# A change to a kernel

A Trainium2 kernel in raw Bass. Each change is traced through the code before it is run; then its result is given, and at the end why.

## The inputs

From the reference program:

~~~python
D_MODEL = 2048
BATCH = 1
SEQ = 256
DEPTH = 2
N_MIXERS = 2
NORM_EPS = 1e-6
ATT_HEADS = 16
ATT_HEAD_DIM = D_MODEL // ATT_HEADS
ATT_WIDTH = ATT_HEADS * ATT_HEAD_DIM
MOBA_BLOCK = 256
MOBA_TOPK = 3
MOBA_QCHUNK = 16
ROPE_THETA = 10000.0
MLSTM_HEADS = 8
MLSTM_V_WIDTH = 2 * D_MODEL
MLSTM_V_DIM = MLSTM_V_WIDTH // MLSTM_HEADS
MLSTM_QK_DIM = MLSTM_V_DIM // 2
MLSTM_QK_WIDTH = MLSTM_HEADS * MLSTM_QK_DIM
MLSTM_CONV = 4
MLSTM_CHUNK = 64
MLSTM_IN_WIDTH = 2 * MLSTM_QK_WIDTH + 3 * MLSTM_V_WIDTH + 2 * MLSTM_HEADS
kernel_name = "hybrid_moba_mlstm_adaln"
_drawn_inputs = setup_inputs
def setup_inputs(seed: int = 0) -> dict:
    key = jax.random.key(seed)
    ks = jax.random.split(key, 16)
    d = D_MODEL
    n_att = (DEPTH + 1) // 2
    n_ml = DEPTH // 2
    nrm = jax.random.normal
    x = nrm(ks[0], (BATCH, SEQ, d), jnp.float32)
    c = nrm(ks[1], (BATCH, d), jnp.float32)
    norm_w = 1.0 + 0.02 * nrm(ks[2], (DEPTH, d), jnp.float32)
    ada_w = nrm(ks[3], (DEPTH, d, 3 * d), jnp.float32) * d ** -0.5
    ada_b = 0.02 * nrm(ks[4], (DEPTH, 3 * d), jnp.float32)
    att_w_in = nrm(ks[5], (n_att, d, 4 * ATT_WIDTH), jnp.float32) * d ** -0.5
    att_q_norm = 1.0 + 0.02 * nrm(ks[6], (n_att, ATT_HEAD_DIM), jnp.float32)
    att_k_norm = 1.0 + 0.02 * nrm(ks[7], (n_att, ATT_HEAD_DIM), jnp.float32)
    att_w_out = nrm(ks[8], (n_att, ATT_WIDTH, d), jnp.float32) * ATT_WIDTH ** -0.5
    mlstm_w_in = nrm(ks[9], (n_ml, d, MLSTM_IN_WIDTH), jnp.float32) * d ** -0.5
    i_bias = 0.1 * nrm(ks[10], (n_ml, MLSTM_HEADS), jnp.float32)
    f_bias = 3.0 + 3.0 * jax.random.uniform(ks[11], (n_ml, MLSTM_HEADS), jnp.float32)
    mlstm_gate_b = jnp.concatenate([i_bias, f_bias], axis=-1)
    mlstm_conv_w = nrm(ks[12], (n_ml, MLSTM_CONV, 2 * MLSTM_QK_WIDTH), jnp.float32) * MLSTM_CONV ** -0.5
    mlstm_norm_w = 1.0 + 0.02 * nrm(ks[13], (n_ml, MLSTM_V_WIDTH), jnp.float32)
    mlstm_w_out = nrm(ks[14], (n_ml, MLSTM_V_WIDTH, d), jnp.float32) * MLSTM_V_WIDTH ** -0.5
    return {"x": x, "c": c, "norm_w": norm_w, "ada_w": ada_w, "ada_b": ada_b,
            "att_w_in": att_w_in, "att_q_norm": att_q_norm, "att_k_norm": att_k_norm,
            "att_w_out": att_w_out, "mlstm_w_in": mlstm_w_in, "mlstm_gate_b": mlstm_gate_b,
            "mlstm_conv_w": mlstm_conv_w, "mlstm_norm_w": mlstm_norm_w, "mlstm_w_out": mlstm_w_out}
def setup_inputs(seed=0):
    import zlib
    import numpy as np
    out = dict(_drawn_inputs(seed))
    spreads = {}
    factors = {'norm_w': 6.063, 'att_q_norm': 8.0, 'att_k_norm': 8.0, 'mlstm_norm_w': 8.0}
    for name, (base, spread) in spreads.items():
        noise = np.random.default_rng([zlib.crc32(name.encode()), seed]).standard_normal(out[name].shape)
        drawn = base * np.exp(spread * noise) if base else spread * noise
        out[name] = __import__('jax').numpy.asarray(drawn.astype(out[name].dtype))
    for name, factor in factors.items():
        out[name] = (out[name] * factor).astype(out[name].dtype)
    return out
~~~

## The kernel

This version passes the check below. Parts that the changes do not touch are left out, as marked.

~~~python
from contextlib import ExitStack
import concourse.bass as bass
from concourse import mybir
ALU = mybir.AluOpType
ACT = mybir.ActivationFunctionType
AX = mybir.AxisListType
F32 = mybir.dt.float32
F32R = mybir.dt.float32r
BF16 = mybir.dt.bfloat16
P = 128
D = 2048
SEQ = 256
NT = SEQ // P
KT = D // P
# ... lines 15 to 19 left out
QK1 = H1 * DK
VW1 = H1 * DV
TAPS = 4
# ... lines 23 to 25 left out
NC = 512
KG = 2
UNIT = KT // KG
BODY = 5 * UNIT
# ... lines 30 to 35 stand in the diff
    return [(u, g, r) for r in places]
BLOCKS0 = [
    [(Q_, 0, 0), (K_, 0, 0)] + unit0(Z_, 0, (0, 1)) + [(Q_, 0, 1)] + unit0(Z_, 1, (0, 1)) + [(K_, 0, 1)]
    + unit0(Z_, 2, (0, 1)) + [(V_, 0, 0), (V_, 0, 1)] + unit0(V_, 1, (0, 1)),
# ... lines 40 to 47 left out
GROUP0 = [0, START, START + 3 * UNIT, START + 7 * UNIT]
LAST0 = GROUP0[G0 - 1] + BODY
def order0():
    out = [g for b in BLOCKS0 for g in b]
    for g in range(1, G0):
        out += [(u, g, r) for u in ((Q_, K_), (Q_, K_, V_), (Q_, K_, V_, Z_))[g - 1] for r in range(UNIT)]
        out += [(O_, g - 1, r) for r in range(UNIT)]
    return out + [(O_, G0 - 1, r) for r in range(UNIT)]
# ... lines 56 to 65 left out
def build(nc, x, c, norm_w, ada_w, ada_b, att_w_in, att_q_norm, att_k_norm, att_w_out,
# ... lines 67 to 71 left out
    ada = [ada_w[l].rearrange("(t p) (s n) -> p t s n", p=P, n=D) for l in range(2)]
# ... lines 73 to 75 left out
    ctx = ExitStack()
    with ctx:
        def sb(name, shape, dt=F32):
            return ctx.enter_context(nc.sbuf_tensor(name, shape, dt))
        raw = sb("raw", [P, LEAD, KG * NC])
        w_hi = sb("w_hi", [P, LEAD, KG * NC], F32R)
# ... lines 82 to 87 stand in the diff
        ada_raw = sb("ada_raw", [P, ADA_SLOTS, 2, NC])
        ada_acc = sb("ada_acc", [P, 2, 2, NC])
        ada_bias = sb("ada_bias", [P, 2, NC])
        gate = sb("gate", [P, D])
        scale_c = sb("scale_c", [P, 2, KT])
        shift_c = sb("shift_c", [P, 2, KT])
# ... lines 94 to 102 left out
        norm_c = sb("norm_c", [P, 2 * KT])
        vnorm_c = sb("vnorm_c", [P, VW1 // P])
        conv_c = sb("conv_c", [P, 2 * QK1 // P, TAPS])
        with ExitStack() as layer0_only:
            rope_a, rope_b = (layer0_only.enter_context(nc.sbuf_tensor(n, [P, 2, NT, HD], F32))
                              for n in ("rope_a", "rope_b"))
        v1_lo = sb("v1_lo", [P, NT, NC], F32R)
# ... lines 110 to 113 left out
        a_dram = nc.dram_tensor("a_scratch", (H1, SEQ), F32, kind="Internal").ap()
        stat = sb("stat", [P, 112])
        with ExitStack() as shared_space:
            work = shared_space.enter_context(nc.sbuf_tensor("work", [P, 9728 + 4 * (SEQ + 3)], F32))
        sb("work_cv", [P, 1024])
        v1_hi = sb("v1_hi", [P, NT, NC], F32R)
        sb("work_gates", [P, 5888 - 2048])
        pT1_hi = sb("pT1_hi", [P, 3 * P], F32R)
        sb("work_decays", [P, 9344 - 6272])
        pT1_lo = sb("pT1_lo", [P, 3 * P], F32R)
        sb("work_rest", [P, 4 * (SEQ + 3)])
        def part(a, n, pat=None, **kw):
# ... lines 126 to 132 stand in the diff
        rows_n = work[0:2 * KT, 9088:9216]
        rows_v = work[0:VW1 // P, 9216:9344]
        h_full = part(4096, 1024, "p (b n) -> p b n", b=2)
        qk_in = part(0, 2048, "p (s t h d) -> p s t h d", s=2, t=NT, h=HG)
        qkT = part(0, 2048, "p (h s t) -> p h s t", h=HG, s=2)
        rot = part(2048, 2048, "p (s t h d) -> p s t h d", s=2, t=NT, h=HG)
        pT0 = part(2048, 1536, "p (h n) -> p h n", h=HG)
        swapped = part(4096, 1024, "p (t h d) -> p t h d", t=NT, h=HG)
        v0 = part(5120, 1024, "p (t n) -> p t n", t=NT)
        p0 = part(7168, 1536, "p (h n) -> p h n", h=HG)
        dump0 = part(7168, 1024, "p (t h d) -> p t h d", t=NT, h=HG)
        y0 = part(8704, 1024, "p (t n) -> p t n", t=NT)
        z_work = part(6144, 1024, "p (t n) -> p t n", t=NT)
        z0 = [z_work, gate[:, 0:NT * NC].rearrange("p (t n) -> p t n", t=NT),
              gate[:, NT * NC:2 * NT * NC].rearrange("p (t n) -> p t n", t=NT), z_work]
        v_pad = part(9728, 1024, "p (t n) -> p t n", t=NT)
        v_of = [v0, v_pad, v0, v0]
        parts = [z0[0], z0[1], z0[2], v_pad]
        xnT = stream[:].rearrange("p t n -> p (t n)").rearrange("p (k s) -> p k s", s=SEQ)
        cv = part(0, 1024, "p (j t) -> p j t", j=4)
        o1 = part(2048, 1024, "p (t n) -> p t n", t=NT)
        z1 = part(3072, 1024, "p (t n) -> p t n", t=NT)
        y1 = part(4096, 1024, "p (t n) -> p t n", t=NT)
        decay = part(5120, 384)
        p1 = part(5504, 384)
        a_bc = part(6272, H1 * 384, "p (h n) -> p h n", h=H1)
        qk_tok = y1
        qk_pad = part(9728, 4 * (SEQ + 3), "p (j t) -> p j t", j=4)
        i_row = work[0:H1, 2048:2304]
        f_row = work[0:H1, 2304:2560]
        e_row = work[0:H1, 2560:2816]
        log_f = work[0:H1, 2816:3072]
        cum_f = work[0:H1, 3072:3328]
        a_row = work[0:H1, 3328:3584]
        m_row = work[0:H1, 3584:3840]
        m_tot = work[0:H1, 3840:4096]
        ident = const[:, C_ID:C_ID + P]
        tri = const[:, C_TRI:C_TRI + SEQ]
# ... lines 171 to 184 left out
        coef1 = stat[:, 92:94]
        neg_m = sb("neg_m", [P, NT, H1])
        floor_m = sb("floor_m", [P, NT, H1])
# ... lines 188 to 193 stand in the diff
        neg_m_flat = neg_m[:].rearrange("p t h -> p (t h)")
        floor_flat = floor_m[:]
        both = [ctx.enter_context(nc.psum_tensor(f"proj{a}", [P, NT, NC], F32)) for a in range(2)]
        mixes = [ctx.enter_context(nc.psum_tensor(f"mix{a}", [P, 2, NC], F32)) for a in range(2)]
        proj = [[both[a][:, t, :] for t in range(NT)] for a in range(2)]
        mix = [mixes[i // 2][:, i % 2, :] for i in range(4)]
        def sem(name):
            return ctx.enter_context(nc.semaphore(name))
        consts_in, rows_in, norms_in, gates_in = (sem(n) for n in (
            "consts_in", "rows_in", "norms_in", "gates_in"))
        x_in, x_again, ones_set, rows_turned = (sem(n) for n in (
            "x_in", "x_again", "ones_set", "rows_turned"))
        cond_ready, rows_out, masks_ready, rope_table = (sem(n) for n in (
            "cond_ready", "rows_out", "masks_ready", "rope_table"))
        pad_zeroed, half_set, hi_ready, lo_ready = (sem(n) for n in (
            "pad_zeroed", "half_set", "hi_ready", "lo_ready"))
        granule_used, ada_tile, ada_bias_in, ada_summed = (sem(n) for n in (
            "granule_used", "ada_tile", "ada_bias_in", "ada_summed"))
        gate_out, mod_out, bias_zeroed, in_evac = (sem(n) for n in (
            "gate_out", "mod_out", "bias_zeroed", "in_evac"))
        out_part, out_evac, xsq_ready, xss_ready = (sem(n) for n in (
            "out_part", "out_evac", "xsq_ready", "xss_ready"))
        xrs_step, xn_act, xn_dve, ht_done = (sem(n) for n in (
            "xrs_step", "xn_act", "xn_dve", "ht_done"))
        h_act, h_ready, rope_part, rope_done = (sem(n) for n in (
            "h_act", "h_ready", "rope_part", "rope_done"))
        qk_rs_step, qkt_done, qkT_ready, s0_done = (sem(n) for n in (
            "qk_rs_step", "qkt_done", "qkT_ready", "s0_done"))
        max_step, p0_ready, inv0_ready, pt0_done = (sem(n) for n in (
            "max_step", "p0_ready", "inv0_ready", "pt0_done"))
        pT0_ready, pv0_done, y_done, yt_done = (sem(n) for n in (
            "pT0_ready", "pv0_done", "y_done", "yt_done"))
        y_hi_ready, y_lo_ready, gate_hi_ready, gate_lo_ready = (sem(n) for n in (
            "y_hi_ready", "y_lo_ready", "gate_hi_ready", "gate_lo_ready"))
        gates_done, g_step, g_act, gate_zeroed = (sem(n) for n in (
            "gates_done", "g_step", "g_act", "gate_zeroed"))
        row_step, a_stored, a_in, bc_masked = (sem(n) for n in (
            "row_step", "a_stored", "a_in", "bc_masked"))
        m_done, mask_step = (sem(n) for n in ("m_done", "mask_step"))
        neg_m_ready, floor_ready, conv_step, qk1_ready = (sem(n) for n in (
            "neg_m_ready", "floor_ready", "conv_step", "qk1_ready"))
        s1_done, d1_ready, p1_ready, den_step = (sem(n) for n in (
            "s1_done", "d1_ready", "p1_ready", "den_step"))
        pt1_done, pT1_ready, pv1_done, sq1_ready = (sem(n) for n in (
            "pt1_done", "pT1_ready", "pv1_done", "sq1_ready"))
        coef_step, y_part, x1_step, x1_chunk = (sem(n) for n in (
            "coef_step", "y_part", "x1_step", "x1_chunk"))
        stored, stream_zeroed, gate_summed = (sem(n) for n in (
            "stored", "stream_zeroed", "gate_summed"))
        xnT_act, z_copied, z_added, z_ready, xsq_dve, h_full_ready, x1_sum = (sem(n) for n in (
            "xnT_act", "z_copied", "z_added", "z_ready", "xsq_dve", "h_full_ready", "x1_sum"))
# ... lines 245 to 253 stand in the diff
        def number(it, c):
            return it * BODY + c
        def two_loads(n):
            later = n - NG0 - HEAD
            return NG0 <= n < NG0 + UNIT or 0 <= later < (H1 - 1) * BODY and later % BODY < UNIT
        def fills(it, c):
# ... lines 260 to 262 left out
            body = range(NG0 + HEAD, NG0 + HEAD + UNIT)
            return it * (BODY // LEAD + sum(n % LEAD == c % LEAD for n in body)) + sum(1 + two_loads(n) for n in same)
        MOD, GATE = 0, 1
        ADA_LATE = 4 * KT
        ADA_GATE0 = ADA_LATE + 4 * KT
        ADA_GATE1 = ADA_GATE0 + 2 * KT
        SUM_AFTER = {10: 1, 21: 2, 36: 3}
        SUM_MOD1 = {70: 4, 87: 5, 95: 6, 110: 7}
        Z_COPIES = ((0, 3), (1, 6), (2, 9), (3, 13))
# ... lines 272 to 278 stand in the diff
            at = {}
            spans = ((-LEAD, 14, KT), (9, 2, 5), (11, 10, 11), (21, 2, 5), (23, 13, 11), (40, 103, 6 * KT))
            n = KT
# ... lines 282 to 312 left out
        def load_raw(sp, it, c, src):
            wait(sp, lo_ready, number(it, c) - LEAD + 1)
            sp.dma_start(raw[:, c % LEAD, :].rearrange("p (t n) -> p t n", t=KG), src
                         ).then_inc(raw_in[c % LEAD], 16)
        def load0(sp, c):
# ... lines 318 to 320 left out
            else:
                load_raw(sp, 0, c, w_in0[:, KG * r:KG * r + KG, u * D + g * NC:u * D + (g + 1) * NC])
        def load_in1(sp, h, it, c, i):
            u, t0 = i // UNIT, KG * (i % UNIT)
            if u == 0:
                wait(sp, lo_ready, number(it, c) - LEAD + 1)
                dst = raw[:, c % LEAD, :].rearrange("p (t j n) -> p t j n", t=KG, j=2)
                for j in range(2):
                    sp.dma_start(dst[:, :, j, :], w_in1[:, t0:t0 + KG, bass.ds(h * DK + j * QK1, DK)]
                                 ).then_inc(raw_in[c % LEAD], 16)
            else:
                load_raw(sp, it, c, w_in1[:, t0:t0 + KG, bass.ds(2 * QK1 + (u - 1) * VW1 + h * DV, NC)])
# ... lines 333 to 338 stand in the diff
            else:
                kind, layer, b = GATE, (n - ADA_GATE0) // (2 * KT), (n - ADA_GATE0) // KT % 2
            cols = [slice(0, 2), slice(b * NC, (b + 1) * NC)] if kind == MOD else \
                [slice(2, 3), slice(b * 2 * NC, (b + 1) * 2 * NC)]
            if n % KT == 0:
# ... lines 344 to 354 stand in the diff
                    load_in1(sp, it + 1, it, NG0 + HEAD + i, i)
                else:
                    load_out(sp, w_out1, it, it, NG0 + HEAD + i, i - HEAD)
                for a in at.get(i - LEAD, []):
                    load_ada(sp, ADA_GATE1 + KT + a)
        def sp_program(sp):
            sp.dma_start(rows_c, c[0].rearrange("(t p) -> t p", p=P)).then_inc(c_in, 16)
            sp.dma_start(const[:], consts[:, 0:C_COS]).then_inc(consts_in, 16)
            sp.dma_start(rows_n, norm_w.rearrange("l (t p) -> (l t) p", p=P)).then_inc(c_in, 16)
# ... lines 364 to 374 stand in the diff
                    load_ada(sp, n)
                if i == 20:
                    sp.dma_start(trig, consts[:, C_COS:C_ALL].rearrange("p (s t d) -> p s t d", s=2, t=NT)
# ... lines 378 to 380 left out
                if i == START:
# ... lines 382 to 385 left out
                    sp.dma_start(gate_w[:], w_in1[:, :, 2 * QK1 + 3 * VW1:]).then_inc(gates_in, 16)
                if i == X_AGAIN:
                    sp.wait_ge(ada_tile, ADA_GATE1)
                    for q in range(CHUNKS):
                        sp.dma_start(ada_raw[:, q], x_v[:, :, q * NC:(q + 1) * NC]).then_inc(x_again, 16)
# ... lines 391 to 401 left out
            for q in range(UNIT):
                load_out(sp, w_out1, H1 - 1, 0, base + q, q)
            for q in range(CHUNKS):
                sp.wait_ge(out_evac, 2 + CHUNKS * (G0 + H1 - 1) + q + 1)
                sp.dma_start(out_v[:, :, q * NC:(q + 1) * NC], stream[:, :, q * NC:(q + 1) * NC]
                             ).then_inc(stored, 16)
            sp.wait_ge(stored, 16 * CHUNKS)
        def hi(act, it, c):
            act.wait_ge(raw_in[c % LEAD], fills(it, c) * 16)
            wait(act, granule_used, number(it, c) - LEAD + 1)
            act.activation(w_hi[:, c % LEAD, :], raw[:, c % LEAD, :], ACT.Copy).then_inc(hi_ready, 1)
        def squares(act, layer, q):
            if layer == 0:
# ... lines 415 to 417 left out
            for t in range(1 if layer and q == CHUNKS - 1 else NT):
                act.activation(xn[:, t, q * NC:(q + 1) * NC], stream[:, t, q * NC:(q + 1) * NC],
                               ACT.Square, scale=float(D) ** -0.5, accum_out=xsq[:, t, q:q + 1]
                               ).then_inc(xsq_ready, 1)
        def norm_act(act, layer):
            act.wait_ge(xrs_step, layer + 1)
            for q in range(CHUNKS):
                if layer == 1 and q > 1:
                    h_make(act, 1, 2 * (q - 2))
                    h_make(act, 1, 2 * (q - 2) + 1)
                act.activation(xn[:, 0, q * NC:(q + 1) * NC], stream[:, 0, q * NC:(q + 1) * NC],
                               ACT.Copy, scale=xrs[:, 0:1]).then_inc(xn_act, 1)
        def turn_bank(layer, q):
            return mix[q % 4] if layer or q < 4 else proj[q // 2 % 2][q % 2]
        def xnT_evac(act, q):
# ... lines 433 to 446 stand in the diff
                act.wait_ge(ht_done, UNIT + q + 1)
            else:
                act.wait_ge(xnT_act, q + 1)
            wait(act, h_ready, UNIT * layer + q - 1)
            for k in range(2):
                kt = 2 * q + k
# ... lines 453 to 459 stand in the diff
                               scale=scale_c[:, layer, kt:kt + 1],
                               bias=shift_c[:, layer, kt:kt + 1]).then_inc(h_act, 1)
        def z_copy(act, j, c):
            act.wait_ge(granule_used, c + 1)
            act.activation(parts[j], mixes[1][:], ACT.Copy).then_inc(z_copied, 1)
# ... lines 465 to 468 left out
        def q_evac(act, g, c):
            wait(act, s0_done, g)
            qk_evac(act, g, 0, c)
        def qk_evac(act, g, u, c):
            act.wait_ge(granule_used, c + 1)
            ps = pair0(u, g, UNIT - 1)
            act.activation(qk_in[:, u].rearrange("p t h d -> p t (h d)"), ps[:], ACT.Copy)
            wait(act, in_evac, in0(g, u) - 1)
# ... lines 477 to 482 left out
        def vz_evac(act, g, u, c, dst, func=ACT.Copy):
            act.wait_ge(granule_used, c + 1)
            act.activation(dst, pair0(u, g, UNIT - 1)[:], func).then_inc(in_evac, 1)
        def copy_evac(act, u, end, dst, func=ACT.Copy):
            act.wait_ge(granule_used, end)
            act.activation(dst, both[u % 2][:], func).then_inc(in_evac, 1)
        def qkT_evac(act, g):
            act.wait_ge(qkt_done, g + 1)
            for i in range(2):
                op = act.activation(qkT[:, 2 * i:2 * i + 2].rearrange("p h s t -> p h (s t)"), mixes[i][:], ACT.Copy)
            op.then_inc(qkT_ready, 1)
        def exp0(act, g):
            act.wait_ge(max_step, 2 * g + 2)
            for h in range(HG):
                for t in range(NT):
                    a, b = (0, P) if t == 0 else (P, 3 * P)
                    i = t * HG + h
                    op = act.activation(p0[:, h, a:b], mix[h][:, a:b], ACT.Exp, scale=q_scale[:, i:i + 1],
                                        bias=neg_max[:, i:i + 1], accum_out=row_sum[:, i:i + 1])
# ... lines 502 to 507 left out
        def y_hi_act(act, n, scales=None, y_hi=y_hi[:]):
# ... lines 509 to 511 left out
            else:
                for f in range(4):
                    op = act.activation(y_hi[:, f, :], mix[2 + f // 2][:, (f % 2) * SEQ:(f % 2 + 1) * SEQ], ACT.Copy,
                                        scale=vnorm_c[:, bass.ds(scales * 4 + f, 1)])
# ... lines 516 to 520 left out
        def qk_copy(act, h, end):
            act.wait_ge(granule_used, end)
            act.activation(qk_tok, both[0][:], ACT.Copy).then_inc(in_evac, 1)
# ... lines 524 to 531 left out
        def decay1(act, h):
# ... lines 533 to 535 left out
            for t in range(NT):
                a, b = (0, P) if t == 0 else (P, 3 * P)
                op = act.activation(decay[:, a:b], a_bc_flat[:, bass.ds(h * 384 + a, b - a)], ACT.Exp,
                                    bias=neg_m_flat[:, bass.ds(h + t * H1, 1)])
            op.then_inc(d1_ready, 1)
        def pT1_evac(act, h):
            act.wait_ge(pt1_done, h + 1)
            act.activation(pT1_hi[:], mix[1][:, 0:3 * P], ACT.Copy).then_inc(pT1_hi_ready, 1)
        def v1_evac(act, h, end):
            act.wait_ge(granule_used, end)
            act.activation(v1_hi[:], both[1][:], ACT.Copy).then_inc(v1_hi_ready, 1)
# ... lines 547 to 570 left out
        def merged(*tables):
            out = {}
            for t in tables:
                for i, tasks in t.items():
# ... lines 575 to 578 left out
        def act_program(act):
            act.wait_ge(consts_in, 16)
            act.activation(mask_b[:], const[:, C_MASK:C_MASK + P], ACT.Copy)
            act.activation(ident_b[:], ident, ACT.Copy).then_inc(masks_ready, 1)
            act.wait_ge(rows_turned, 1)
            act.activation(cond[:], proj[1][0][:, 0:KT], ACT.Silu).then_inc(cond_ready, 1)
            for q in range(CHUNKS):
                squares(act, 0, q)
            norm_act(act, 0)
# ... lines 588 to 595 stand in the diff
                 54: [lambda: exp0(act, 0)], 58: [lambda: pT0_evac(act, 0)], 60: [lambda: z_silu(act)],
                 65: [lambda: y_hi_act(act, 0)], 68: [lambda: gates_hi(act)]},
                *[{GROUP0[g] + 7: [lambda g=g: q_evac(act, g, GROUP0[g] + 7)],
                   GROUP0[g] + 15: [lambda g=g: qk_evac(act, g, 1, GROUP0[g] + 15)],
# ... lines 600 to 611 left out
            for q in range(4, UNIT):
                h_make(act, 1, q)
# ... lines 614 to 628 left out
                act_group1(act, H1 - 1, it, NG0 + HEAD)))
            run(act, hi, 0, NG0 + HEAD + (H1 - 1) * BODY, UNIT - LEAD, {})
        def lo(dve, it, c):
            dve.wait_ge(hi_ready, number(it, c) + 1)
# ... lines 633 to 641 stand in the diff
            else:
                if n >= ADA_GATE1:
                    dve.wait_ge(gate_summed, 2 * ((n - ADA_GATE1) // KT + 1))
                else:
                    wait(dve, ada_summed, n // KT - 1)
                dve.wait_ge(ada_bias_in, (n // KT + 1) * 16)
                other = ada_bias[:].rearrange(flat)
            dve.scalar_tensor_tensor(out=sum_, in0=w, scalar=cond[:, t:t + 1], in1=other,
                                     op0=ALU.mult, op1=ALU.add).then_inc(ada_tile, 1)
        def mod_evac(dve, bank, k, layer, b):
            dve.wait_ge(ada_summed, k + 1)
            at = slice(b * 4 + layer * KT, b * 4 + layer * KT + 4)
            dve.tensor_copy(shift_flat[:, at], mix[bank][:, 0:4])
            dve.scalar_tensor_tensor(out=scale_flat[:, at], in0=mix[bank][:, 4:8], scalar=1.0, in1=norm_c[:, at],
                                     op0=ALU.add, op1=ALU.mult).then_inc(mod_out, 1)
        def z_add(dve, j, c, sem_, value):
            dve.wait_ge(granule_used, c + 1)
            dve.wait_ge(sem_, value)
            dve.tensor_tensor(parts[j], pair0(*ORDER0[c])[:], parts[j], ALU.add).then_inc(z_added, 1)
        def norm_sum(dve, layer):
            dve.wait_ge(xsq_ready, NT * CHUNKS * (layer + 1) - layer)
            if layer:
                dve.wait_ge(xsq_dve, 1)
            dve.wait_ge(half_set, 1)
            dve.tensor_reduce(xss, xsq, AX.X, ALU.add).then_inc(xss_ready, 1)
        def norm_scale(dve, layer):
            dve.wait_ge(xrs_step, layer + 1)
            for q in range(CHUNKS):
                if layer == 1 and q > 1:
                    h_rest(dve, 1, 2 * (q - 2))
                    h_rest(dve, 1, 2 * (q - 2) + 1)
# ... lines 673 to 687 stand in the diff
        def rope_tables(dve):
            dve.wait_ge(norms_in, 48)
            half = HD // 2
            for i in range(2):
                for t in range(NT):
                    dve.tensor_tensor(rope_a[:, i, t, :], trig[:, 0, t, :], qk_norm[:, i, :], ALU.mult)
                    dve.tensor_tensor(rope_b[:, i, t, 0:half], trig[:, 1, t, 0:half], qk_norm[:, i, half:HD], ALU.mult)
                    op = dve.tensor_tensor(rope_b[:, i, t, half:HD], trig[:, 1, t, half:HD], qk_norm[:, i, 0:half],
                                           ALU.mult)
            op.then_inc(rope_table, 1)
        def rope(dve, g, u):
            half = HD // 2
            dve.wait_ge(in_evac, in0(g, u))
            wait(dve, rope_done, 2 * g + u)
            if u == 0:
                wait(dve, pv0_done, g)
            src, dst = qk_in[:, u], rot[:, u]
            a = rope_a[:, u].rearrange("p t (o d) -> p t o d", o=1)
            b = rope_b[:, u].rearrange("p t (o d) -> p t o d", o=1)
            dve.tensor_tensor(dst, src, a.to_broadcast([P, NT, HG, HD]), ALU.mult)
            dve.tensor_tensor(swapped[:, :, :, 0:half], src[:, :, :, half:HD],
                              b[:, :, :, 0:half].to_broadcast([P, NT, HG, half]), ALU.mult)
            op = dve.tensor_tensor(swapped[:, :, :, half:HD], src[:, :, :, 0:half],
                                   b[:, :, :, half:HD].to_broadcast([P, NT, HG, half]), ALU.mult)
            op.then_inc(rope_part, 1)
            dve.wait_ge(rope_part, 3 * g + 1 + u)
            flat = "p t h d -> p (t h d)"
            op = dve.tensor_tensor(dst.rearrange(flat), dst.rearrange(flat), swapped.rearrange(flat), ALU.add)
# ... lines 716 to 723 left out
        def max0(dve, g):
# ... lines 725 to 729 left out
            dve.tensor_scalar(q_scale, qk_rs[:, 0:8], SCALE0, None, ALU.mult).then_inc(max_step, 1)
            dve.wait_ge(max_step, 2 * g + 1)
            dve.scalar_tensor_tensor(out=neg_max, in0=row_max, scalar=-1.0, in1=q_scale,
                                     op0=ALU.mult, op1=ALU.mult).then_inc(max_step, 1)
# ... lines 734 to 751 left out
        def y_lo_dve(dve, n, scales=None, y_hi=y_hi[:], y_lo=y_lo[:]):
# ... lines 753 to 757 left out
            else:
                for f in range(4):
                    src = mix[2 + f // 2][:, (f % 2) * SEQ:(f % 2 + 1) * SEQ]
# ... lines 761 to 765 left out
        def out_evac0(dve, o, q, c):
# ... lines 767 to 769 left out
            dve.tensor_tensor(x_q, pair0(O_, o, 2 * q)[:], x_q, ALU.add).then_inc(out_evac, 1)
        def out_evac1(dve, o, q, end):
            dve.wait_ge(granule_used, end)
            dve.wait_ge(out_evac, o * CHUNKS + (q + 2))
            dve.tensor_tensor(scaled, both[q % 2][:], gate_both(q), ALU.mult).then_inc(out_part, 1)
            dve.wait_ge(out_part, (o - G0) * CHUNKS + (q + 1))
            x_q = stream[:, :, q * NC:(q + 1) * NC]
            dve.tensor_tensor(x_q, scaled, x_q, ALU.add).then_inc(out_evac, 1)
        def x1_base(dve, q):
# ... lines 779 to 782 left out
            dve.tensor_tensor(x_q, x_q, gate_both(q), ALU.mult).then_inc(x1_step, 1)
            dve.wait_ge(x1_step, q + 1)
            dve.tensor_tensor(x_q, x_q, ada_raw[:, q], ALU.add).then_inc(x1_sum, 1)
        def layer0_end(dve, q, c):
# ... lines 787 to 789 left out
            dve.tensor_tensor(last, pair0(O_, G0 - 1, 2 * q)[:], gate_both(q), ALU.mult).then_inc(out_evac, 1)
            dve.wait_ge(out_evac, 2 + CHUNKS * (G0 - 1) + q + 1)
            x_q = stream[:, :, q * NC:(q + 1) * NC]
            dve.tensor_tensor(x_q, last, x_q, ALU.add).then_inc(x1_chunk, 1)
        def square_last(dve):
# ... lines 795 to 797 left out
            dve.scalar_tensor_tensor(out=xn[:, 1, q * NC:(q + 1) * NC], in0=x_t, scalar=1.0 / D, in1=x_t,
                                     op0=ALU.mult, op1=ALU.mult, accum_out=xsq[:, 1, q:q + 1]).then_inc(xsq_dve, 1)
        def conv(dve, h, tap):
            if tap == 0:
                dve.wait_ge(qk_padded, h + 1)
            for j in range(4):
                w = conv_flat[:, bass.ds(h * (2 * TAPS) + ((j // 2) * (QK1 // P) + j % 2) * TAPS + tap, 1)]
                src = qk_pad[:, j, tap:tap + SEQ]
# ... lines 806 to 834 left out
        def pT1_rest(dve, h):
            dve.wait_ge(pT1_hi_ready, h + 1)
            dve.tensor_tensor(pT1_lo[:], mix[1][:, 0:3 * P], pT1_hi[:].bitcast(F32), ALU.subtract).then_inc(pT1_ready, 1)
# ... lines 838 to 869 left out
        def gates_evac(act):
            act.wait_ge(gates_done, 1)
            act.activation(f_row, mix[0][F_ROW:F_ROW + H1, 0:SEQ], ACT.Identity, bias=gate_b[F_ROW:F_ROW + H1, :])
            act.activation(i_row, mix[0][0:H1, 0:SEQ], ACT.Identity, bias=gate_b[0:H1, :]).then_inc(g_act, 1)
        def gates_log(act):
# ... lines 875 to 877 left out
            act.activation(e_row, e_row, ACT.Ln, bias=ones[0:H1, 0:1]).then_inc(g_act, 1)
# ... lines 879 to 885 left out
        def floor_exp(act):
            act.wait_ge(m_done, 1)
            act.activation(neg_m_flat, mix[2][:, 0:16], ACT.Copy, scale=-1.0).then_inc(neg_m_ready, 1)
            act.activation(floor_m[:].rearrange("p t h -> p (t h)"), mix[2][:, 16:32], ACT.Exp, scale=-1.0
                           ).then_inc(floor_ready, 1)
        def gates_a(dve):
            dve.wait_ge(g_act, 1)
            dve.scalar_tensor_tensor(out=e_row, in0=f_row, scalar=-1.0, in1=f_row, op0=ALU.mult, op1=ALU.min
                                     ).then_inc(g_step, 1)
        def gates_rows(dve):
# ... lines 896 to 899 left out
            dve.tensor_tensor_scan(out=cum_f, data0=log_f, data1=log_f, initial=0.0, op0=ALU.add, op1=ALU.min
# ... lines 901 to 907 left out
            dve.tensor_tensor(m_tot, cum_f, m_row, ALU.add).then_inc(row_step, 1)
        def bc_mask(dve):
            dve.wait_ge(a_in, 16)
            below = const[:, C_MASK:C_MASK + P].rearrange("p (o n) -> p o n", o=1).to_broadcast([P, H1, P])
            dve.tensor_tensor(a_bc[:, :, 0:P], a_bc[:, :, P:2 * P], below, ALU.add)
            dve.tensor_tensor(a_bc[:, :, 2 * P:3 * P], a_bc[:, :, 2 * P:3 * P], below, ALU.add).then_inc(bc_masked, 1)
        def dve_group1(dve, h, y_at):
            return merged({9 + tap: [lambda tap=tap: conv(dve, h, tap)] for tap in range(TAPS)},
                          {15: [lambda: p1_out(dve, h), lambda: v1_rest(dve, h)],
# ... lines 917 to 923 stand in the diff
                if n == 8:
                    dve.wait_ge(conv_turned, 1)
                    dve.tensor_copy(vnorm_c[:], proj[0][1][:, 128:160])
                    dve.tensor_copy(conv_flat, proj[0][1][:, 0:P]).then_inc(rows_out, 1)
                if n == 9:
                    norm_sum(dve, 0)
                if n == 11:
# ... lines 931 to 938 stand in the diff
                *[{GROUP0[g] + 8 + (g == 2): [lambda g=g: rope(dve, g, 0)],
                   GROUP0[g] + late0(g) + 16: [lambda g=g: rope(dve, g, 1)],
                   GROUP0[g] + late0(g) + 22: [lambda g=g: max0(dve, g)],
                   GROUP0[g] + late0(g) + 25: [lambda g=g: inv0(dve, g)],
                   GROUP0[g] + late0(g) + 32: [lambda g=g: y0_out(dve, g)]} for g in range(1, G0)],
                {GROUP0[1] + 35: [lambda: y_lo_dve(dve, 1)], GROUP0[2] + 34: [lambda: y_lo_dve(dve, 2)],
# ... lines 945 to 953 stand in the diff
            run(dve, lo, 0, 0, NG0 - LEAD, layer0, -LEAD, sums)
            for q in range(CHUNKS):
                layer0_end(dve, q, LAST0 + 2 * q + 1)
# ... lines 957 to 961 left out
            for q in range(4, UNIT):
                h_rest(dve, 1, q)
# ... lines 964 to 966 left out
            run(dve, lo, 0, NG0, HEAD, merged(
                {8: [lambda: gates_a(dve)], 9: [lambda: gates_rows(dve)], 13: [lambda: bc_mask(dve)]},
                dve_group1(dve, 0, 31),
                {i: [lambda a=a: take_ada(dve, ADA_GATE1 + a) for a in g] for i, g in AT_GATE1[0].items()}))
# ... lines 971 to 973 left out
            run(dve, lo, 0, NG0 + HEAD, BODY, merged(
                {1: [lambda: y_lo_dve(dve, G0, 0)], HEAD: [lambda: dve.wait_ge(gate_out, 2 * CHUNKS)]},
                dve_group1(dve, 1, 32), evacs1(0),
                {i: [lambda a=a: take_ada(dve, ADA_GATE1 + KT + a) for a in g] for i, g in AT_GATE1[1].items()}))
# ... lines 978 to 991 left out
        def gpsimd_program(pool):
# ... lines 993 to 1002 left out
            def norm_power(layer):
                pool.wait_ge(xss_ready, layer + 1)
                pool.tensor_tensor(xrs, xss, neg_half[:, 0:2], ALU.pow).then_inc(xrs_step, 1)
            norm_power(0)
            pool.wait_ge(h_act, KT)
# ... lines 1008 to 1011 left out
            for g in range(G0):
                pool.wait_ge(in_evac, in0(g, 1))
                pool.tensor_tensor(qk_rs, qk_ss, per_hd[:], ALU.mult).then_inc(qk_rs_step, 1)
                pool.wait_ge(qk_rs_step, 3 * g + 1)
                pool.tensor_tensor(qk_rs, qk_rs, eps_c[:], ALU.add).then_inc(qk_rs_step, 1)
# ... lines 1017 to 1019 left out
            pool.memset(qk_pad[:, :, 0:TAPS - 1], 0.0).then_inc(pad_zeroed, 1)
            norm_power(1)
            with pool.Fori(0, H1) as h:
                pool.wait_ge(sq1_ready, h + 1)
                pool.wait_ge(den_step, 3 * h + 3)
                pool.tensor_tensor(t1, inv1, inv1, ALU.mult).then_inc(coef_step, 1)
# ... lines 1026 to 1030 left out
                pool.tensor_tensor(coef1, t1, inv1, ALU.mult).then_inc(coef_step, 1)
# ... lines 1032 to 1037 left out
        def unit_wait(pe, n, u, o):
            wait(pe, in_evac, n - 1)
            if u < 2:
                pe.wait_ge(out_evac, o * CHUNKS + (1 + u))
        def granule0(pe, c):
# ... lines 1043 to 1049 left out
            for k in range(KG):
                kt = KG * r + k
# ... lines 1052 to 1056 left out
        def claim0(pe, c):
            u, g, r = ORDER0[c]
            if c < START:
                pe.wait_ge(h_ready, r + 1)
                for first, sem_, value in ((2, mod_out, 1), (5, z_copied, 1), (8, z_copied, 2), (12, mod_out, 2),
# ... lines 1062 to 1081 left out
        def granule_in(pe, it, c, u, r, banks=None):
            pe.wait_ge(lo_ready, number(it, c) + 1)
            for k in range(KG):
                kt = KG * r + k
# ... lines 1086 to 1108 left out
        def turn_rows(pe):
            pe.wait_ge(consts_in, 16)
            pe.wait_ge(c_in, 32)
            pe.transpose(proj[1][0][:, 0:KT], rows_c, ident[0:KT, 0:KT]).then_inc(rows_turned, 1)
            pe.transpose(proj[0][0][:, 32:64], rows_n, ident[0:32, 0:32]).then_inc(norm_turned, 1)
            pe.wait_ge(rows_in, 32)
            pe.transpose(proj[0][1][:, 128:160], rows_v, ident[0:32, 0:32])
            for j in range(2 * QK1 // P):
                op = pe.transpose(proj[0][1][:, j * TAPS:(j + 1) * TAPS], conv_rows[:, j * P:(j + 1) * P],
                                  ident[0:TAPS, 0:TAPS])
            op.then_inc(conv_turned, 1)
        def turn_x(pe, layer, q):
            pe.wait_ge(xn_act, CHUNKS * layer + q // 2 + 1)
            pe.wait_ge(xn_dve, CHUNKS * layer + q // 2 + 1)
# ... lines 1123 to 1129 stand in the diff
                    op = pe.transpose(turn_bank(layer, q)[:, k * SEQ + t * P:k * SEQ + (t + 1) * P],
                                      xn[:, t, kt * P:(kt + 1) * P], ident)
            op.then_inc(ht_done, 1)
        def mod_sum(pe, bank, k, which):
            pe.wait_ge(ada_tile, k * KT + KT)
            for j in range(8):
                op = pe.matmul(mix[bank][:, j:j + 1], ada_acc[:, which, j // 4, j % 4 * P:(j % 4 + 1) * P],
                               ones[:, 0:1], start=True, stop=True)
            op.then_inc(ada_summed, 1)
        def gate_sum(pe, bank, b):
            first = (ADA_GATE0 if b < CHUNKS else ADA_GATE1) // KT
            pe.wait_ge(ada_tile, (first + b % CHUNKS // 2 + 1) * KT)
            op = pe.matmul(mix[bank][:], ones[:], ada_acc[:, b // 2 % 2, b % 2, :], start=True, stop=True)
            op.then_inc(gate_summed, 1)
        def turn_qk0(pe, g, free, count):
            pe.wait_ge(rope_done, 2 * g + 2)
            wait(pe, y_lo_ready, g)
# ... lines 1147 to 1149 left out
            for h in range(HG):
                for u in range(2):
                    for t in range(NT):
                        op = pe.transpose(mix[h][:, (u * NT + t) * P:(u * NT + t + 1) * P], rot[:, u, t, h, :], ident)
# ... lines 1154 to 1156 left out
        def scores0(pe, g):
            pe.wait_ge(qkT_ready, g + 1)
            for h in range(HG):
                q, k = qkT[:, h, 0, :], qkT[:, h, 1, :]
                pe.matmul(mix[h][:, 0:P], q[:, 0:P], k[:, 0:P], start=True, stop=False)
# ... lines 1162 to 1185 left out
        def turn_y(pe, n, y, mods=None):
            if mods is not None:
                pe.wait_ge(mod_out, mods)
# ... lines 1189 to 1194 left out
        def sum_behind(pe, bank_sem, count, sum_, *args):
# ... lines 1196 to 1237 left out
        def pv1(pe, h):
# ... lines 1239 to 1241 left out
            for i, (bank, t, start, stop) in enumerate(((2, 0, True, True), (3, 0, True, False), (3, 1, False, True))):
                w = slice(i * P, (i + 1) * P)
                op = three(pe, mix[bank][:], pT1_hi[:, w], pT1_lo[:, w], v1_hi[:, t, :], v1_lo[:, t, :], start, stop)
# ... lines 1245 to 1248 left out
        def pe_segment(pe, it, base, group, o, tasks, out_too, before=None):
            for i in range(BODY if out_too else HEAD):
                u, r = i // UNIT, i % UNIT
# ... lines 1252 to 1261 left out
        def pe_program(pe):
# ... lines 1263 to 1265 left out
            pe.wait_ge(masks_ready, 1)
            pe.wait_ge(cond_ready, 1)
            pe.wait_ge(xn_act, CHUNKS)
# ... lines 1269 to 1276 stand in the diff
            layer0 = merged(
                {i: [lambda i=i, k=k: sum_behind(pe, *sum_free[i], mod_sum, 3, k, k % 2)]
                 for i, k in (SUM_AFTER | SUM_MOD1).items()},
                {51: [lambda: turn_qk0(pe, 0, z_added, 6)], 53: [lambda: scores0(pe, 0)],
                 58: [lambda: turn_p0(pe, 0)], 62: [lambda: pv0(pe, 0)], 65: [lambda: turn_y(pe, 0, y0)]},
                *[{GROUP0[g] + late0(g) + 20: [lambda g=g, free_=free_: turn_qk0(pe, g, *free_)],
# ... lines 1283 to 1285 left out
                  for g, free_ in ((1, (mod_out, 5)), (2, (mod_out, 7)), (3, (gate_out, 2)))],
# ... lines 1287 to 1300 left out
            def rest_of_h(i):
                if 0 < i < 5:
                    turn_x(pe, 1, i + 3)
                pe.wait_ge(h_ready, UNIT + i + 1)
# ... lines 1305 to 1374 left out
~~~

## The check

Each version is built for the chip and then run in the instruction-level simulator with its race detector on. The run must end, and the outputs must be finite and agree with the reference within bounds. A version can fail by a data race, a semaphore race, a deadlock, NaN or inf, wrong values, a read of memory that it has not written, or a refusal by the build. The simulator fills memory that was never written with NaN and refuses most reads of bytes that still belong to an earlier tile. The race detector takes semaphore waits and drains, with what follows from them, as order. Queue order serves between TensorE's matmuls and transposes, except in the row-tile case below; on another engine it does not order a compute instruction's write after an earlier compute instruction's read, whatever the distance. It also counts as data races, when nothing orders them, two engines on one PSUM bank and 32-partition quadrant, reads included; two matmuls from different row tiles of one tiling mode into one bank and quadrant; and two Pool instructions in which different Q7 cores both read or both write the same 16 partitions, the cores being counted from each operand's start partition. A wait on an engine's compute instruction covers its earlier compute instructions. Most reads of SBUF or PSUM bytes last written under another tensor's name are refused, padding included.

## Change 1, to the kernel above

~~~diff
--- before.py
+++ after.py
@@ -30,6 +30,7 @@
 HEAD = 4 * UNIT
 LEAD = 5
 ADA_SLOTS = 4
+ADA_START = 8
 CHUNKS = D // NC
 Q_, K_, V_, Z_, O_ = range(5)
 def unit0(u, g, places):
@@ -82,6 +83,8 @@
         w_lo = sb("w_lo", [P, LEAD, KG * NC], F32R)
         h_hi = sb("h_hi", [P, KT, SEQ], F32R)
         h_lo = sb("h_lo", [P, KT, SEQ], F32R)
+        with ExitStack() as opening_only:
+            ada_more = opening_only.enter_context(nc.sbuf_tensor("ada_more", [P, 2, 2, NC], F32))
         y_hi = sb("y_hi", [P, 4, SEQ], F32R)
         y_lo = sb("y_lo", [P, 4, SEQ], F32R)
         stream = sb("stream", [P, NT, D])
@@ -126,7 +129,7 @@
             v = work[:, a:a + n]
             return v.rearrange(pat, **kw) if pat else v
         xn = part(0, 4096, "p (t n) -> p t n", t=NT)
-        conv_rows = work[0:TAPS, 4096:8192]
+        conv_rows = raw[:].rearrange("p l n -> p (l n)")[0:TAPS, 0:2 * QK1]
         qk_norm = part(8192, 256, "p (s d) -> p s d", s=2)
         trig = part(8448, 512, "p (s t d) -> p s t d", s=2, t=NT)
         rows_c = work[0:KT, 8960:9088]
@@ -188,6 +191,8 @@
         a_bc_flat = part(6272, H1 * 384)
         y_hi_last, y_lo_last = h_hi[:, 0:4, :], h_lo[:, 0:4, :]
         scaled = ada_raw[:, 0]
+        ada_slot = [ada_raw[:, i] for i in range(ADA_SLOTS)] + [ada_more[:, i] for i in range(2)] + [
+            part(a, 1024, "p (s n) -> p s n", s=2) for a in (5120, 7168)]
         scale_flat = scale_c[:].rearrange("p l t -> p (l t)")
         shift_flat = shift_c[:].rearrange("p l t -> p (l t)")
         conv_flat = conv_c[:].rearrange("p j k -> p (j k)")
@@ -245,9 +250,8 @@
         qk_turned, qk_padded = (sem(n) for n in ("qk_turned", "qk_padded"))
         v1_hi_ready, pT1_hi_ready = (sem(n) for n in ("v1_hi_ready", "pT1_hi_ready"))
         c_in, conv_turned, norm_turned = (sem(n) for n in ("c_in", "conv_turned", "norm_turned"))
-        norm_out = sem("norm_out")
         raw_in = [ctx.enter_context(nc.semaphore(f"raw_in{i}")) for i in range(LEAD)]
-        ada_in = [ctx.enter_context(nc.semaphore(f"ada_in{i}")) for i in range(ADA_SLOTS)]
+        ada_in = [ctx.enter_context(nc.semaphore(f"ada_in{i}")) for i in range(ADA_START)]
         def wait(eng, sem, value):
             if not isinstance(value, int) or value > 0:
                 eng.wait_ge(sem, value)
@@ -272,7 +276,7 @@
         Z_ADDS = ((0, 17, z_copied, 1), (1, 20, z_copied, 2), (2, 27, z_copied, 3), (3, 32, z_copied, 4),
                   (0, 35, z_added, 1), (0, 47, z_added, 5), (1, 51, z_added, 2), (2, 53, z_added, 3),
                   (3, 55, z_added, 4))
-        X_AFTER = {3: [0, 1], 4: [2], 5: [3]}
+        X_AFTER = {3: [0, 1], 4: [2, 3]}
         X_AGAIN = 147
         SUM_GATE0 = [(129, 3), (130, 2), (148, 3), (149, 2)]
         def takes0():
@@ -333,6 +337,12 @@
         def load_out(sp, w, g, it, c, q):
             t0 = KG * (q % 2)
             load_raw(sp, it, c, w[:, bass.ds(g * 4 + t0, KG), (q // 2) * NC:(q // 2 + 1) * NC])
+        def slot_of(n):
+            return n % (ADA_START if n < ADA_LATE else ADA_SLOTS)
+        def slot_fills(n):
+            if n < ADA_LATE:
+                return n // ADA_START + 1
+            return ADA_LATE // ADA_START + (n - ADA_LATE) // ADA_SLOTS + 1
         def load_ada(sp, n):
             if n < ADA_GATE0:
                 kind, layer, b = MOD, n // ADA_LATE, n % ADA_LATE // KT
@@ -344,11 +354,11 @@
                 wait(sp, ada_tile, n - KT + 1)
                 bias = ada_bias[0:1] if kind == MOD else ada_bias[0:1].rearrange("p s n -> p (s n)")
                 sp.dma_start(bias, ada_rows[layer:layer + 1, cols[0], cols[1]]).then_inc(ada_bias_in, 16)
-            wait(sp, ada_tile, n - ADA_SLOTS + 1)
-            dst = ada_raw[:, n % ADA_SLOTS]
+            wait(sp, ada_tile, n + 1 - (ADA_START if n < ADA_LATE + ADA_SLOTS else ADA_SLOTS))
+            dst = ada_slot[slot_of(n)]
             if kind == GATE:
                 dst = dst.rearrange("p s n -> p (s n)")
-            sp.dma_start(dst, ada[layer][:, n % KT, cols[0], cols[1]]).then_inc(ada_in[n % ADA_SLOTS], 16)
+            sp.dma_start(dst, ada[layer][:, n % KT, cols[0], cols[1]]).then_inc(ada_in[slot_of(n)], 16)
         def sp_group1(sp, it, at={}):
             for i in range(BODY):
                 if i < HEAD:
@@ -364,11 +374,12 @@
             sp.wait_ge(bias_zeroed, 1)
             for n in range(KT):
                 load_ada(sp, n)
-                if n == ADA_SLOTS - 1:
+                if n == 3:
                     sp.dma_start(rows_v, mlstm_norm_w[0].rearrange("(t p) -> t p", p=P)).then_inc(rows_in, 16)
                     sp.dma_start(conv_rows, mlstm_conv_w[0]).then_inc(rows_in, 16)
                 for q in X_AFTER.get(n, []):
                     sp.dma_start(stream[:, :, q * NC:(q + 1) * NC], x_v[:, :, q * NC:(q + 1) * NC]).then_inc(x_in, 16)
+            sp.wait_ge(conv_turned, 1)
             for i in range(-LEAD, NG0 - LEAD):
                 load0(sp, i + LEAD)
                 for n in TAKES0.get(i, []):
@@ -433,14 +444,8 @@
             act.wait_ge(ht_done, q + 1)
             act.activation(xnT[:, 2 * q:2 * q + 2, :].rearrange("p k s -> p (k s)"), turn_bank(0, q)[:], ACT.Copy
                            ).then_inc(xnT_act, 1)
-        def mod_evac0(act, b):
-            act.wait_ge(ada_summed, b + 1)
-            act.activation(shift_c[:, 0, 4 * b:4 * b + 4], mix[3][:, 0:4], ACT.Copy)
-            act.wait_ge(norm_out, 1)
-            for kt in range(4 * b, 4 * b + 4):
-                op = act.activation(scale_c[:, 0, kt:kt + 1], mix[3][:, 4 + kt % 4:5 + kt % 4], ACT.Identity,
-                                    scale=norm_c[:, kt:kt + 1], bias=norm_c[:, kt:kt + 1])
-            op.then_inc(mod_out, 1)
+        def by_both(layer, q):
+            return q % 2 == 1 if layer else q == 0
         def h_make(act, layer, q):
             act.wait_ge(mod_out, q // 2 + 1 if layer == 0 else 2 * CHUNKS)
             if layer:
@@ -453,7 +458,7 @@
                 src = turn_bank(layer, q)[:, k * SEQ:(k + 1) * SEQ] if layer else xnT[:, kt, :]
                 op = act.activation(h_hi[:, kt, :], src, ACT.Identity, scale=scale_c[:, layer, kt:kt + 1],
                                     bias=shift_c[:, layer, kt:kt + 1])
-                if layer and q % 2:
+                if by_both(layer, q):
                     op.then_inc(h_act, 1)
                     continue
                 act.activation(h_full[:, q % 2, k * SEQ:(k + 1) * SEQ], src, ACT.Identity,
@@ -588,8 +593,8 @@
             for q in range(UNIT):
                 xnT_evac(act, q)
             layer0 = merged(
-                {-5: [lambda: mod_evac0(act, 0), lambda: h_make(act, 0, 0)], -4: [lambda: h_make(act, 0, 1)]},
-                {i: [lambda b=b: mod_evac0(act, b), lambda b=b: h_make(act, 0, 2 * b), lambda b=b: h_make(act, 0, 2 * b + 1)]
+                {-5: [lambda: h_make(act, 0, 0)], -4: [lambda: h_make(act, 0, 1)]},
+                {i: [lambda b=b: h_make(act, 0, 2 * b), lambda b=b: h_make(act, 0, 2 * b + 1)]
                  for i, b in SUM_AFTER.items()},
                 {41: [lambda: q_evac(act, 0, 41)], 43: [lambda: qk_evac(act, 0, 1, 43)],
                  45: [lambda: vz_evac(act, 0, V_, 45, v0)], 51: [lambda: qkT_evac(act, 0)],
@@ -633,9 +638,9 @@
             dve.tensor_tensor(w_lo[:, c % LEAD, :], raw[:, c % LEAD, :], w_hi[:, c % LEAD, :].bitcast(F32),
                               ALU.subtract).then_inc(lo_ready, 1)
         def take_ada(dve, n):
-            dve.wait_ge(ada_in[n % ADA_SLOTS], (n // ADA_SLOTS + 1) * 16)
+            dve.wait_ge(ada_in[slot_of(n)], slot_fills(n) * 16)
             t, flat = n % KT, "p s n -> p (s n)"
-            w, sum_ = ada_raw[:, n % ADA_SLOTS].rearrange(flat), ada_acc[:, n // KT % 2].rearrange(flat)
+            w, sum_ = ada_slot[slot_of(n)].rearrange(flat), ada_acc[:, n // KT % 2].rearrange(flat)
             if t:
                 dve.wait_ge(ada_tile, n)
                 other = sum_
@@ -673,15 +678,21 @@
                 dve.tensor_scalar(xn[:, 1, q * NC:(q + 1) * NC], stream[:, 1, q * NC:(q + 1) * NC],
                                   xrs[:, 1:2], None, ALU.mult).then_inc(xn_dve, 1)
         def h_rest(dve, layer, q):
-            dve.wait_ge(h_act, KT * layer + 2 * (q + 1))
-            if layer and q % 2:
+            if by_both(layer, q):
+                if layer:
+                    dve.wait_ge(ht_done, UNIT + q + 1)
+                else:
+                    dve.wait_ge(xnT_act, q + 1)
                 for k in range(2):
                     kt = 2 * q + k
-                    op = dve.tensor_scalar(h_full[:, 1, k * SEQ:(k + 1) * SEQ],
-                                           turn_bank(1, q)[:, k * SEQ:(k + 1) * SEQ],
-                                           scale_c[:, 1, kt:kt + 1], shift_c[:, 1, kt:kt + 1], ALU.mult, ALU.add)
+                    src = turn_bank(1, q)[:, k * SEQ:(k + 1) * SEQ] if layer else xnT[:, kt, :]
+                    if layer:
+                        dve.wait_ge(h_act, KT + 2 * (q + 1))
+                    op = dve.tensor_scalar(h_full[:, q % 2, k * SEQ:(k + 1) * SEQ], src,
+                                           scale_c[:, layer, kt:kt + 1], shift_c[:, layer, kt:kt + 1], ALU.mult, ALU.add)
                 op.then_inc(h_full_ready, 1)
-                dve.wait_ge(h_full_ready, q // 2 + 1)
+                dve.wait_ge(h_full_ready, layer + layer * (q // 2) + 1)
+            dve.wait_ge(h_act, KT * layer + 2 * (q + 1))
             dve.tensor_tensor(h_lo[:, 2 * q:2 * q + 2, :].rearrange("p k t -> p (k t)"), h_full[:, q % 2, :],
                               h_hi[:, 2 * q:2 * q + 2, :].rearrange("p k t -> p (k t)").bitcast(F32),
                               ALU.subtract).then_inc(h_ready, 1)
@@ -917,7 +928,7 @@
                            18: [lambda: pT1_rest(dve, h)], 25: [lambda: y1_part(dve, h)], y_at: [lambda: y1_out(dve, h)]})
         def dve_program(dve):
             dve.wait_ge(norm_turned, 1)
-            dve.tensor_copy(norm_c[:], proj[0][0][:, 32:64]).then_inc(norm_out, 1)
+            dve.tensor_copy(norm_c[:], proj[0][0][:, 32:64])
             dve.wait_ge(cond_ready, 1)
             for n in range(KT):
                 take_ada(dve, n)
@@ -931,8 +942,8 @@
                     norm_scale(dve, 0)
             outs = [GROUP0[g + 1] - UNIT for g in (1, 2)] + [LAST0 - UNIT]
             layer0 = merged(
-                *[{i + 1: [lambda b=b: h_rest(dve, 0, 2 * b)], i + 2: [lambda b=b: h_rest(dve, 0, 2 * b + 1)]}
-                  for i, b in SUM_AFTER.items()],
+                {-5: [lambda: mod_evac(dve, 3, 0, 0, 0), lambda: h_rest(dve, 0, 0)]},
+                {i: [lambda b=b: mod_evac(dve, 3, b, 0, b)] for i, b in SUM_AFTER.items()},
                 {38: [lambda: rope_tables(dve), lambda: dve.wait_ge(rope_table, 1)], 42: [lambda: rope(dve, 0, 0)], 45: [lambda: rope(dve, 0, 1)], 53: [lambda: max0(dve, 0)],
                  56: [lambda: inv0(dve, 0)], 63: [lambda: y0_out(dve, 0)], 65: [lambda: y_lo_dve(dve, 0)],
                  69: [lambda: gates_lo(dve)], 72: [lambda: dve.wait_ge(stream_zeroed, 1)]},
@@ -945,9 +956,11 @@
                  GROUP0[3] + 34: [lambda: y_lo_dve(dve, 3, None, y_hi_last, y_lo_last)]},
                 {i + 1: [lambda k=k: mod_evac(dve, 3, k, 1, k - 4)] for i, k in SUM_MOD1.items()},
                 {i: [lambda n=n: take_ada(dve, n) for n in ns] for i, ns in TAKES0.items()},
-                {-5: [lambda: h_rest(dve, 0, 0)], -4: [lambda: h_rest(dve, 0, 1)]},
+                {-4: [lambda: h_rest(dve, 0, 1)]},
                 {i: [lambda q=q: x1_base(dve, q)] for q, i in enumerate((147, 148, 150, 152))})
             sums = merged(
+                *[{i + 1: [lambda b=b: h_rest(dve, 0, 2 * b)], i + 2: [lambda b=b: h_rest(dve, 0, 2 * b + 1)]}
+                  for i, b in SUM_AFTER.items()],
                 {args[1]: [lambda args=args: z_add(dve, *args)] for args in Z_ADDS},
                 {first + 2 * q + 1: [lambda o=o, q=q, first=first: out_evac0(dve, o, q, first + 2 * q + 1)]
                  for o, first in enumerate(outs) for q in range(CHUNKS)})
@@ -1123,7 +1136,7 @@
             if layer and q >= 4:
                 pe.wait_ge(h_act, KT + 2 * (q - 3))
                 if q % 2:
-                    pe.wait_ge(h_full_ready, (q - 4) // 2 + 1)
+                    pe.wait_ge(h_full_ready, (q - 4) // 2 + 2)
             for k in range(2):
                 for t in range(NT):
                     kt = 2 * q + k
@@ -1269,8 +1282,9 @@
             pe.wait_ge(xn_dve, CHUNKS)
             for q in range(UNIT):
                 turn_x(pe, 0, q)
+            pe.wait_ge(xnT_act, 4)
+            mod_sum(pe, 3, 0, 0)
             pe.wait_ge(xnT_act, UNIT)
-            mod_sum(pe, 3, 0, 0)
             free = [(y_lo_ready, G0 - 1)] * 2 + [(y_lo_ready, G0)] * 2
             sum_free = {10: (z_copied, 3), 21: (z_added, 2), 36: (z_added, 5), 70: (y_lo_ready, 1), 87: (pT0_ready, 2),
                         95: (y_lo_ready, 2), 110: (pT0_ready, 3)}
~~~

### Trace

1. Hunks in order.
- `ADA_START = 8`, a new constant.
- `ada_more`, 8 KiB per partition, freed before `y_hi` and `y_lo`.
- `conv_rows` moves from `work` to `raw`.
- `ada_slot` lists eight slots: four in `ada_raw`, two in `ada_more`, and `work` at 5120 and 7168.
- Semaphore `norm_out` goes; `ada_in` grows to 8.
- `X_AFTER` sends x chunks 2 and 3 after n=4.
- `slot_of`, `slot_fills` and new waits in `load_ada`.
- SP loads the rows after n=3 and waits `conv_turned` before granule loads.
- `mod_evac0` on ACT goes; `by_both` is added, and `h_make` uses it.
- ACT's tasks lose `mod_evac0`.
- `take_ada` uses the new slots.
- `h_rest` gets a layer-0 path through `scale_c`, `shift_c`, `xnT` and `h_full`.
- The `norm_c` copy loses its increment.
- DVE takes over `mod_evac` for layer 0, at -5 and 10, 21, 36.
- The task at -5 moves, and later `h_rest` calls go to `sums`.
- PE waits one more on `h_full_ready`.
- PE's first `mod_sum` on `mix[3]` moves before the last xnT wait.

2. Space. `ada_more` is 2*2*512*4 = 8192 bytes. `y_hi` and `y_lo` are 4*256*4 = 4096 bytes each, 8192 together, so the freed range is taken up by those two and the total does not grow. The listed semaphores come to roughly 110, against the 256 on the core in the Trainium skill's overview, of which some are reserved.

3. `conv_rows`. `raw` holds 5*1024 = 5120 elements per partition, and 2*QK1 = 4096 fits. The DMA after n=3 writes it, PE transposes it after `rows_in` 32 and increments `conv_turned`. SP then runs `sp.wait_ge(conv_turned, 1)` before `load0`. Could that wait block for ever? The rows DMAs are issued before it, and the PE's `turn_rows` needs only `consts_in`, `c_in` and `rows_in`. It closes.

4. Slot counts.
- n=0..7 load with no wait, into slots 0..7.
- n=8 waits `ada_tile` 1, slot 0, and `slot_fills` gives 2, so DVE waits 32.
- n=63: slot 7, wait 56, fills 8. The earlier user was n=55, which raises `ada_tile` to 56.
- n=64: slot 0, wait 57, earlier user 56; fills 8+0+1 = 9.
- n=67: slot 3, wait 60, earlier user 59.
- n=68: slot 0, wait 65, earlier user 64; fills 10.

Each slot has its own semaphore, and a refill follows the take of the previous one. The counts close.

5. Do slots 4 to 7 meet later users? The spans put n=16..31 from i=-5, n=32..47 at 9..20 and n=48..63 at 21..34. Slot 6 covers 5120..6143, later `v0` (ACT at 45). Slot 7 covers 7168..8191, later `dump0` and `p0`. The printed neighbours are `h_full` 4096..5119, `z_work` 6144..7167 and `qk_norm` from 8192, which are disjoint. The Q evacuation at 41 waits `granule_used` 42. PE's granule 41 follows `lo` of 41, which DVE runs at i=36 if `run` starts at -LEAD, after the takes through 34. `y_hi` is written whole at 65, later still. These close on the printed lines; the body of `run` is left out.

6. Moved `mod_sum`. `turn_bank(0, 3)` is `mix[3]`; its evacuation is the fourth `xnT_act` increment, and PE now waits 4. Turns q=4..7 sit in `proj`, so no bank is shared. It closes.

7. `norm_c` without `norm_out`. The copy runs on DVE, and `mod_evac` reads `norm_c` on DVE. Between them DVE increments `ada_tile` to 16, PE waits for 16 in `mod_sum`, then raises `ada_summed`, and DVE runs `dve.wait_ge(ada_summed, k + 1)`. That chain orders the copy before the read.

8. `mod_evac` on layer 0: bank 3, k=b, columns 4b..4b+3. It computes (mix + 1) * norm_c, the same as the removed mix * norm_c + norm_c. One tensor input is in PSUM and one in SBUF, which is legal. `mod_out` still reaches 1..4 in order, now from one engine.

9. The task at -5: `{-5: [lambda: mod_evac(dve, 3, 0, 0, 0), lambda: h_rest(dve, 0, 0)]}`. Write side:
- `dve.tensor_copy(shift_flat[:, at], ...)` writes `shift_c[:, 0, 0:4]`.
- `dve.scalar_tensor_tensor(out=scale_flat[:, at], ...)` writes `scale_c[:, 0, 0:4]` and increments `mod_out`.

Read side, in `h_rest(dve, 0, 0)`: `by_both(0, 0)` is `q == 0`, True. DVE runs `dve.wait_ge(xnT_act, 0 + 1)`, then for k=0 a `tensor_scalar` with pointer scalars `scale_c[:, 0, 0:1]` and `shift_c[:, 0, 0:1]`. What waits for the write to complete?
- The `xnT_act` increment comes from ACT's xnT evacuations, which precede ACT's layer-0 tasks and depend on nothing in `mod_evac`.
- `dve.wait_ge(h_act, KT + ...)` sits under `if layer:` and is skipped.
- The layer-0 wait on `h_act` 2, which does follow `mod_out` through `h_make`, comes after both `tensor_scalar` instructions.
- The wait on `ada_summed` stands before the write.

So nothing orders the read after the write except DVE's queue.

10. Is queue order enough? The Trainium skill's VectorE page says the drain between DVE operations does not make a same-engine read after write safe, and that a [P,1] value used as the next operation's per-partition scalar was read stale in every trial without a semaphore. The code elsewhere waits for just this: `dve.wait_ge(rope_table, 1)` stands between `rope_tables` and `rope`, and `dve.wait_ge(max_step, 2 * g + 1)` between writing and reading `q_scale`. The check takes waits and drains as order, with queue order accepted for TensorE. The access is unordered, on every schedule.

11. Does layer 1 share this? There DVE waits `h_act` KT+2(q+1), and ACT's `h_make` had waited `mod_out` 8, so `scale_c` is complete. The same wait keeps ACT and DVE off one bank. `h_full_ready` becomes 1 in layer 0, then 2 at q=1 and 3 at q=3; `layer + layer*(q//2) + 1` gives 1, 2, 3. PE at q=5 waits 2, at q=7 waits 3. These counts close.

12. Later sums. PE's sum at 10 waits `z_copied` 3, which ACT raises at its task 9. DVE at i=10 waits for `ada_summed` 2, while granules up to about 14 already have their `lo`. The same holds at 21, where `z_added` 2 comes from DVE at 17 and 20, and at 36, where `z_added` 5 comes at 35. No cycle shows.

13. Weighing. Slots, counts, banks and space close. The fault is DVE's read of `scale_c` and `shift_c` for kt 0 and 1 immediately after its own writes, with no wait on `mod_out`. It is met at the opening of layer 0, before any output exists, and does not depend on timing. The forecast is a data race reported on `scale_c` or `shift_c`; wrong or NaN values would only follow it.

Verdict before the run: it fails with a data race (chance of passing: 6 in 100).

### Result

The version failed with a data race.

~~~text
RaceCondition: Single-core race (core 0)
READ(scale_c) without proper synchronization with prior op WRITE(scale_c) which is DVE instruction #27, but this READ is only synchronized with DVE instructions through #24.
Prior Instruction I-3155 : DVE TensorScalarPtr out=[dt.float32@scale_c_set:[[32, 128], [1, 4]]] in=[dt.float32@mix1_set+516:[[1024, 128], [1, 4]], 1, dt.float32@norm_c_set:[[32, 128], [1, 4]]] op0=AluOpType.add reverse0=False op1=AluOpType.mult reverse1=False apply_transpose=False is_tensor_scalar_addr=False is_scalar_tensor_tensor=True is_tensor_tensor_scan=False negate_second_output=False  update:S[mod_out]++1
Current Instruction I-3157 : DVE TensorScalarPtr wait:S[xnT_act]>=1 out=[dt.float32@work_set+4096:[[10764, 128], [1, 256]]] in=[dt.float32@stream_set:[[4096, 128], [1, 256]], dt.float32@scale_c_set:[[32, 128], [1, 1]], dt.float32@shift_c_set:[[32, 128], [1, 1]]] op0=AluOpType.mult reverse0=False op1=AluOpType.add reverse1=False apply_transpose=False is_tensor_scalar_addr=False is_scalar_tensor_tensor=False is_tensor_tensor_scan=False negate_second_output=False 
~~~

## Trying a fix

Steps 9 and 10 found this fault. I-3155 is `mod_evac`'s write of `scale_c`, DVE instruction #27, which raises `mod_out`; I-3157 is the k=0 `tensor_scalar` of `h_rest(dve, 0, 0)`, holding only `xnT_act` >= 1 and ordered through #24.

~~~diff
--- before.py
+++ after.py
@@ -683,4 +683,5 @@
                     dve.wait_ge(ht_done, UNIT + q + 1)
                 else:
+                    dve.wait_ge(mod_out, 1)
                     dve.wait_ge(xnT_act, q + 1)
                 for k in range(2):
~~~

`mod_out` 1 comes from the write of `scale_c`, and a wait on it also covers the earlier copy into `shift_c`. Both pointer scalars of kt 0 and 1 are then ordered. The increment stands earlier in the same DVE program, so no cycle arises, and no count or space changes. ACT's `h_make` of q=2 waits `h_ready` 1, which covers the new reads of `xnT`. The remaining risk is a fault in left-out lines. Chance of passing: 85 in 100.

The patched version passed the check.

The run passed, which confirms that the added wait on `mod_out` orders both pointer scalars after their write in the simulator; the patched version was not run on a chip. The patch cures the fault and takes back no part of the change. It holds DVE at the opening of layer 0 until its own two writes are complete, so they cannot overlap the read. The printed lines show no other place to mend: the later layer-0 calls of `h_rest` read no scale.

## Why change 1 failed

The deciding rule: DVE queue order does not order a read after a write. The check takes semaphore waits and drains as order and names queue order as serving between TensorE instructions, and the Trainium skill's VectorE page gives the same rule for the chip. Here the write and the read are neighbours, so a chip is likely harmed too (not run).

In the passing kernel ACT wrote and read layer 0's `scale_c`, with `h_make` waiting on `mod_out`; DVE's `h_rest` read no scale in layer 0.

The trace in hindsight. The forecast was right; steps 9 and 10 decided it, and both hold. Steps 3, 5 and 12 rest partly on left-out lines: `run`, `turn_rows`' caller and the bodies of `granule0` and `claim0`. The patched version's pass, with only the added wait, settles for the simulator their doubts about slots 4 to 7, the `conv_turned` wait and the later sums.

To carry over. When a change puts the write and the read of a value, such as a [P,1] scale or shift, on one DVE queue, check that a drain, or a wait whose count can be reached only after the write has completed, stands between the write and the first read. The write's own semaphore serves, and so does a later increment that follows from it, as `h_act` does in layer 1. A wait that does not follow from the write (here `xnT_act`), or one placed after the read, does not serve.
